# A change to a kernel

A Trainium2 kernel in Tile. Each change is traced through the code before it is run; then its result is given, and at the end why.

## The reference

~~~python
import numpy as np
def setup_inputs():
    B, S, D = 8, 8192, 512
    return {
        "x": np.random.randn(B, S, D).astype(np.float32),
        "lengths": np.random.randint(16, S, size=(B,)).astype(np.int64),
        "w": np.random.randn(D, D).astype(np.float32),
    }
def reference(x, lengths, w):
    B, S, D = x.shape
    pos = np.arange(S)[None, :, None]
    mask = (pos < lengths[:, None, None]).astype(np.float32)
    masked = x * mask
    cs = np.cumsum(masked, axis=1)
    midpoints = (lengths // 2).clip(0)
    b_idx = np.arange(B)
    mid_features = cs[b_idx, midpoints, :]
    return np.matmul(mid_features[:, None, :], w).squeeze(1).astype(np.float32)
import numpy as _np_drawn
_drawn = setup_inputs
def setup_inputs():
    _np_drawn.random.seed(118111574)
    return _drawn()
~~~

## The kernel

This version passes the check below.

~~~python
from contextlib import ExitStack
import concourse.bass as bass
import concourse.tile as tile
from concourse import mybir
from concourse._compat import with_exitstack
F32 = mybir.dt.float32
I32 = mybir.dt.int32
ALU = mybir.AluOpType
ds = bass.ds
P = 128
@with_exitstack
def kernel_body(
    ctx: ExitStack,
    tc: tile.TileContext,
    x: bass.AP,
    lengths: bass.AP,
    w: bass.AP,
    out: bass.AP,
):
    nc = tc.nc
    ctx.enter_context(nc.allow_non_contiguous_dma(reason="lengths"))
    B, S, D = x.shape
    G = 4
    BLK = P * G
    NB = S // 2 // BLK
    KC = D // P
    STEP = 32
    xf = x.rearrange("b s d -> (b s) d")
    lens_words = lengths.tensor.reshape([B]).bitcast(I32).ap().rearrange("(o t) -> o t", o=1)
    ctx.enter_context(tc.tile_critical(no_gpsimd_drain=True))
    def sb(name, shape, dt=F32):
        return ctx.enter_context(nc.sbuf_tensor(name, shape, dt))
    def ps(name, shape):
        return ctx.enter_context(nc.psum_tensor(name, shape, F32))
    def sem(name):
        return tc.alloc_semaphore(name)
    xt = sb("xt", [P, 2, NB, G, D])
    rem = sb("rem", [P, B, G, D])
    wt = sb("wt", [P, KC, D])
    lens = sb("lens", [P, 2 * B], I32)
    cnt = sb("cnt", [P, B], I32)
    cap = sb("cap", [P, B], I32)
    row = sb("row", [P, 1], I32)
    mask = sb("mask", [P, B, B])
    sel = sb("sel", [P, 2 * B - 1])
    zero = sb("zero", [1, D])
    fold_i = sb("fold_i", [P, B], I32)
    fold = sb("fold", [P, B])
    s_sb = sb("s_sb", [P, D])
    mf_sb = sb("mf_sb", [P, KC, B])
    o_sb = sb("o_sb", [P, P])
    s_ps = ps("s_ps", [P, D])
    mf_ps = ps("mf_ps", [P, D])
    o_ps = ps("o_ps", [P, D])
    s_full = [[sem(f"full{b}_{k}") for k in range(NB)] for b in range(B)]
    s_rem = [[sem(f"rem{b}_{k}") for k in range(3)] for b in range(B)]
    s_free = [sem(f"free{b}") for b in range(B)]
    s_w, s_len, s_out = sem("w"), sem("len"), sem("out")
    s_pool, s_dve, s_pe = sem("pool"), sem("dve"), sem("pe")
    def counts(eng):
        regs = [eng.alloc_register(f"n_{eng.engine.name}_{i}") for i in range(2 * B)]
        eng.load(regs, lens_words)
        for b in range(B):
            length, n = regs[2 * b], regs[2 * b + 1]
            eng.reg_alu(n, length, 1, ALU.logical_shift_right)
            eng.reg_alu(n, n, 1, ALU.add)
            eng.reg_alu(n, n, length, ALU.min)
        return regs[1::2], regs[0]
    def whole_blocks(eng, n, body, k=0):
        if k < NB:
            with eng.If_cmp(n, BLK * (k + 1), "IS_GE"):
                body(k)
                whole_blocks(eng, n, body, k + 1)
    DVE_SEL, DVE_MASK = 3, 12
    block = ctx.enter_context(nc.Block(no_gpsimd_drain=True))
    @block.sync
    def _(sp):
        ns, t = counts(sp)
        def wait_free(b, k):
            if b >= 0:
                with sp.If_cmp(ns[b], BLK * (k + 1), "IS_GE"):
                    sp.wait_ge(s_free[b], k + 1)
                with sp.Else():
                    wait_free(b - 2, k)
        for b in range(B):
            def load_block(k):
                wait_free(b - 2, k)
                sp.dma_start(
                    out=xt[:, b % 2, k],
                    in_=x[b, k * BLK:(k + 1) * BLK].rearrange("(p g) d -> p g d", g=G),
                ).then_inc(s_full[b][k], 16)
            whole_blocks(sp, ns[b], load_block)
        def rows(b, first, count):
            return xf[ds(sp.snap(first) + b * S, count)]
        sp.wait_ge(s_pool, 1)
        for b in range(B):
            base = sp.alloc_register(f"base{b}")
            sp.reg_alu(t, ns[b], 256, ALU.bitwise_and)
            with sp.If_cmp(t, 1, "IS_GE"):
                sp.reg_alu(base, ns[b], ~(2 * 256 - 1), ALU.bitwise_and)
                sp.dma_start(
                    out=rem[:, b, 0:2],
                    in_=rows(b, base, 256).rearrange("(p g) d -> p g d", g=2),
                ).then_inc(s_rem[b][0], 16)
            sp.reg_alu(t, ns[b], 128, ALU.bitwise_and)
            with sp.If_cmp(t, 1, "IS_GE"):
                sp.reg_alu(base, ns[b], ~(2 * 128 - 1), ALU.bitwise_and)
                sp.dma_start(out=rem[:, b, 2], in_=rows(b, base, 128)).then_inc(s_rem[b][1], 16)
            sp.reg_alu(t, ns[b], 127, ALU.bitwise_and)
            sp.reg_alu(base, ns[b], ~127, ALU.bitwise_and)
            def load_last(lo, hi):
                if hi - lo == STEP:
                    sp.dma_start(out=rem[:hi, b, 3], in_=rows(b, base, hi)).then_inc(s_rem[b][2], 16)
                    return
                mid = (lo + hi) // 2
                with sp.If_cmp(t, mid, "IS_GT"):
                    load_last(mid, hi)
                with sp.Else():
                    load_last(lo, mid)
            with sp.If_cmp(t, 1, "IS_GE"):
                load_last(0, 128)
        sp.wait_ge(s_dve, DVE_MASK + 3)
        for j in range(0, 4, 2):
            sp.dma_start(out=out[:, j * P:(j + 1) * P], in_=o_sb[32 * j:32 * j + B]).then_inc(s_out, 16)
        sp.wait_ge(s_out, 64)
    @block.scalar
    def _(act):
        act.dma_start(out=lens[:], in_=lens_words.to_broadcast((P, 2 * B))).then_inc(s_len, 16)
        act.dma_start(out=wt[:], in_=w.rearrange("(kc p) d -> p kc d", p=P)).then_inc(s_w, 16)
        act.wait_ge(s_dve, DVE_MASK + 3)
        for j in range(1, 4, 2):
            act.dma_start(out=out[:, j * P:(j + 1) * P], in_=o_sb[32 * j:32 * j + B]).then_inc(s_out, 16)
    @block.gpsimd
    def _(pool):
        pool.memset(rem[:, :, 3], 0.0).then_inc(s_pool, 1)
        pool.iota(row[:], pattern=[[0, 1]], base=0, channel_multiplier=1)
        pool.iota(fold_i[:], pattern=[[-1, B]], base=128, channel_multiplier=1).then_inc(s_pool, 1)
    @block.vector
    def _(dve):
        done = 0
        def step(do, *args, **kw):
            nonlocal done
            if done:
                dve.wait_ge(s_dve, done)
            do(*args, **kw).then_inc(s_dve, 1)
            done += 1
        step(dve.memset, zero[:], 0.0)
        step(dve.memset, sel[:], 0.0)
        step(dve.memset, sel[:, B - 1:B], 1.0)
        assert done == DVE_SEL
        step(dve.memset, mask[:], 0.0)
        step(dve.memset, o_ps[:, :P], 0.0)
        dve.wait_ge(s_len, 16)
        step(dve.tensor_scalar, out=cnt[:], in0=lens[:, ::2], scalar1=1, scalar2=None,
             op0=ALU.logical_shift_right)
        step(dve.tensor_scalar, out=cap[:], in0=cnt[:], scalar1=1, scalar2=None, op0=ALU.add)
        step(dve.tensor_tensor, out=cnt[:], in0=cap[:], in1=lens[:, ::2], op=ALU.min)
        step(dve.tensor_scalar, out=cap[:], in0=cnt[:], scalar1=127, scalar2=None,
             op0=ALU.bitwise_and)
        dve.wait_ge(s_pool, 2)
        step(dve.tensor_tensor, out=mask[:].rearrange("p a b -> p (a b)")[:, ::B + 1], in0=cap[:],
             in1=row[:].to_broadcast((P, B)), op=ALU.is_gt)
        step(dve.tensor_scalar, out=cnt[:], in0=fold_i[:], scalar1=31, scalar2=None,
             op0=ALU.bitwise_and)
        step(dve.tensor_scalar, out=fold[:], in0=cnt[:], scalar1=0, scalar2=None, op0=ALU.is_equal)
        assert done == DVE_MASK
        dve.wait_ge(s_pe, 1)
        step(dve.tensor_copy, out=s_sb[:], in_=s_ps[:])
        dve.wait_ge(s_pe, 2)
        step(dve.tensor_copy, out=mf_sb[:].rearrange("p a b -> p (a b)"), in_=mf_ps[:, :KC * B])
        dve.wait_ge(s_pe, 3)
        step(dve.tensor_copy, out=o_sb[:], in_=o_ps[:, :P])
    @block.tensor
    def _(pe):
        ns, t = counts(pe)
        def add(j, weights, rows):
            return pe.matmul(s_ps[32 * j:32 * j + weights.shape[-1]], lhsT=weights, rhs=rows,
                             start=False, stop=False, skip_group_check=True,
                             tile_position=(0, 32 * j))
        pe.wait_ge(s_dve, DVE_SEL)
        for j in range(4):
            pe.matmul(s_ps[32 * j:32 * j + 32], lhsT=zero[:, :32], rhs=zero[:],
                      start=True, stop=False, skip_group_check=True, tile_position=(0, 32 * j))
        for b in range(B):
            one = sel[:, B - 1 - b:2 * B - 1 - b]
            def add_block(k):
                pe.wait_ge(s_full[b][k], 16)
                for j in range(G):
                    mm = add(j, one, xt[:, b % 2, k, j])
                mm.then_inc(s_free[b], 1)
            whole_blocks(pe, ns[b], add_block)
        pe.wait_ge(s_dve, DVE_MASK)
        for b in range(B):
            one = sel[:, B - 1 - b:2 * B - 1 - b]
            pe.reg_alu(t, ns[b], 256, ALU.bitwise_and)
            with pe.If_cmp(t, 1, "IS_GE"):
                pe.wait_ge(s_rem[b][0], 16)
                for j in range(2):
                    add(j, one, rem[:, b, j])
            pe.reg_alu(t, ns[b], 128, ALU.bitwise_and)
            with pe.If_cmp(t, 1, "IS_GE"):
                pe.wait_ge(s_rem[b][1], 16)
                add(2, one, rem[:, b, 2])
            pe.reg_alu(t, ns[b], 127, ALU.bitwise_and)
            with pe.If_cmp(t, 1, "IS_GE"):
                pe.wait_ge(s_rem[b][2], 16)
                add(3, mask[:, b], rem[:, b, 3])
        for j in range(4):
            mm = pe.matmul(s_ps[32 * j:32 * j + 32], lhsT=zero[:, :32], rhs=zero[:],
                           start=False, stop=True, skip_group_check=True,
                           tile_position=(0, 32 * j))
        mm.then_inc(s_pe, 1)
        pe.wait_ge(s_dve, DVE_MASK + 1)
        for kc in range(KC):
            mm = pe.matmul(mf_ps[:, kc * B:(kc + 1) * B], lhsT=s_sb[:, kc * P:(kc + 1) * P],
                           rhs=fold[:], start=True, stop=True)
        mm.then_inc(s_pe, 1)
        pe.wait_ge(s_dve, DVE_MASK + 2)
        pe.wait_ge(s_w, 16)
        for kc in range(KC):
            for j in range(4):
                mm = pe.matmul(o_ps[32 * j:32 * j + B, :P], lhsT=mf_sb[:, kc],
                               rhs=wt[:, kc, j * P:(j + 1) * P],
                               start=(kc == 0), stop=(kc == KC - 1), tile_position=(0, 32 * j))
        mm.then_inc(s_pe, 1)
_INS = ['x', 'lengths', 'w']
_OUTS = [((8, 512), 'float32')]
def kernel(**inputs):
    import numpy as _np
    import concourse.bacc as _bacc
    import concourse.tile as _tile
    from concourse import mybir as _mybir
    from concourse.bass_utils import run_bass_kernel_spmd as _run
    nc = _bacc.Bacc("TRN2", target_bir_lowering=False, num_devices=1)
    arrays, args = {}, []
    for name in _INS:
        a = _np.ascontiguousarray(inputs[name])
        if a.dtype.kind in "iu":
            a = a.astype(_np.int64)
        arrays[f"in_{name}_dram"] = a
        args.append(nc.dram_tensor(f"in_{name}_dram", a.shape, _mybir.dt.from_np(a.dtype), kind="ExternalInput").ap())
    for i, (shape, dtype) in enumerate(_OUTS):
        dt = _mybir.dt.from_np(_np.dtype(dtype))
        args.append(nc.dram_tensor(f"out_{i}_dram", shape, dt, kind="ExternalOutput").ap())
    with _tile.TileContext(nc) as tc:
        kernel_body(tc, *args)
    r = _run(nc, [arrays], core_ids=[0])
    got = tuple(r.results[0][f"out_{i}_dram"] for i in range(len(_OUTS)))
    return got[0]
~~~

## The check

Each version is built for the chip and then run in the instruction-level simulator with its race detector on. The run must end, and the outputs must be finite and agree with the reference within bounds. A version can fail by a data race, a semaphore race, a deadlock, NaN or inf, wrong values, a read of memory that it has not written, or a refusal by the build. The simulator fills memory that was never written with NaN and refuses most reads of bytes that still belong to an earlier tile. Tile gives a tile its slot at its first write; tiles of one tag take their slots in the order in which the code first writes them, while other ready work may be reordered; a deadlock over slots is found when the kernel is built.

## Change 1, to the kernel above

~~~diff
--- before.py
+++ after.py
@@ -24,7 +24,8 @@
     BLK = P * G
     NB = S // 2 // BLK
     KC = D // P
-    STEP = 32
+    PARTS = [(256, 0, 2), (128, 1, 4), (64, 3, 8)]
+    LAST = (7, 8)
     xf = x.rearrange("b s d -> (b s) d")
     lens_words = lengths.tensor.reshape([B]).bitcast(I32).ap().rearrange("(o t) -> o t", o=1)
     ctx.enter_context(tc.tile_critical(no_gpsimd_drain=True))
@@ -40,8 +41,12 @@
     lens = sb("lens", [P, 2 * B], I32)
     cnt = sb("cnt", [P, B], I32)
     cap = sb("cap", [P, B], I32)
-    row = sb("row", [P, 1], I32)
-    mask = sb("mask", [P, B, B])
+    pid = sb("pid", [P, 1], I32)
+    tmp = sb("tmp", [P, 1], I32)
+    bits = sb("bits", [P, 1], I32)
+    thr_i = sb("thr_i", [P, G], I32)
+    thr = sb("thr", [P, G], I32)
+    mask = sb("mask", [P, B * (G * B + 1)])
     sel = sb("sel", [P, 2 * B - 1])
     zero = sb("zero", [1, D])
     fold_i = sb("fold_i", [P, B], I32)
@@ -53,29 +58,38 @@
     mf_ps = ps("mf_ps", [P, D])
     o_ps = ps("o_ps", [P, D])
     s_full = [[sem(f"full{b}_{k}") for k in range(NB)] for b in range(B)]
-    s_rem = [[sem(f"rem{b}_{k}") for k in range(3)] for b in range(B)]
+    s_rem = [sem(f"rem{b}") for b in range(B)]
     s_free = [sem(f"free{b}") for b in range(B)]
     s_w, s_len, s_out = sem("w"), sem("len"), sem("out")
-    s_pool, s_dve, s_pe = sem("pool"), sem("dve"), sem("pe")
-    def counts(eng):
-        regs = [eng.alloc_register(f"n_{eng.engine.name}_{i}") for i in range(2 * B)]
-        eng.load(regs, lens_words)
-        for b in range(B):
-            length, n = regs[2 * b], regs[2 * b + 1]
-            eng.reg_alu(n, length, 1, ALU.logical_shift_right)
-            eng.reg_alu(n, n, 1, ALU.add)
-            eng.reg_alu(n, n, length, ALU.min)
-        return regs[1::2], regs[0]
+    s_pool, s_dve, s_pe, s_act = sem("pool"), sem("dve"), sem("pe"), sem("act")
+    class Counts:
+        def __init__(self, eng):
+            self.eng = eng
+            self.t = eng.alloc_register(f"t_{eng.engine.name}")
+            self.regs = []
+        def __getitem__(self, b):
+            while len(self.regs) <= b:
+                eng, t = self.eng, self.t
+                i = len(self.regs)
+                n = eng.alloc_register(f"n_{eng.engine.name}_{i}")
+                eng.load(t, lens_words[:, 2 * i:2 * i + 1])
+                eng.reg_alu(n, t, 1, ALU.logical_shift_right)
+                eng.reg_alu(n, n, 1, ALU.add)
+                eng.reg_alu(n, n, t, ALU.min)
+                self.regs.append(n)
+            return self.regs[b]
     def whole_blocks(eng, n, body, k=0):
         if k < NB:
             with eng.If_cmp(n, BLK * (k + 1), "IS_GE"):
                 body(k)
                 whole_blocks(eng, n, body, k + 1)
-    DVE_SEL, DVE_MASK = 3, 12
+    POOL_REM = 1 + B
+    DVE_SEL, DVE_MASK = 3, 28
     block = ctx.enter_context(nc.Block(no_gpsimd_drain=True))
     @block.sync
     def _(sp):
-        ns, t = counts(sp)
+        ns = Counts(sp)
+        t = ns.t
         def wait_free(b, k):
             if b >= 0:
                 with sp.If_cmp(ns[b], BLK * (k + 1), "IS_GE"):
@@ -92,49 +106,58 @@
             whole_blocks(sp, ns[b], load_block)
         def rows(b, first, count):
             return xf[ds(sp.snap(first) + b * S, count)]
-        sp.wait_ge(s_pool, 1)
-        for b in range(B):
-            base = sp.alloc_register(f"base{b}")
-            sp.reg_alu(t, ns[b], 256, ALU.bitwise_and)
-            with sp.If_cmp(t, 1, "IS_GE"):
-                sp.reg_alu(base, ns[b], ~(2 * 256 - 1), ALU.bitwise_and)
-                sp.dma_start(
-                    out=rem[:, b, 0:2],
-                    in_=rows(b, base, 256).rearrange("(p g) d -> p g d", g=2),
-                ).then_inc(s_rem[b][0], 16)
-            sp.reg_alu(t, ns[b], 128, ALU.bitwise_and)
-            with sp.If_cmp(t, 1, "IS_GE"):
-                sp.reg_alu(base, ns[b], ~(2 * 128 - 1), ALU.bitwise_and)
-                sp.dma_start(out=rem[:, b, 2], in_=rows(b, base, 128)).then_inc(s_rem[b][1], 16)
-            sp.reg_alu(t, ns[b], 127, ALU.bitwise_and)
-            sp.reg_alu(base, ns[b], ~127, ALU.bitwise_and)
+        sp.wait_ge(s_pool, POOL_REM)
+        base = sp.alloc_register("base")
+        for b in range(B):
+            for count, first, step in PARTS:
+                sp.reg_alu(t, ns[b], count, ALU.bitwise_and)
+                with sp.If_cmp(t, 1, "IS_GE"):
+                    sp.reg_alu(base, ns[b], ~(2 * count - 1), ALU.bitwise_and)
+                    sp.dma_start(
+                        out=rem[first::step, b],
+                        in_=rows(b, base, count).rearrange("(p g) d -> p g d", g=G),
+                    ).then_inc(s_rem[b], 16)
+                with sp.Else():
+                    sp.sem_inc(s_rem[b], 16)
+            sp.reg_alu(t, ns[b], 63, ALU.bitwise_and)
+            sp.reg_alu(base, ns[b], ~63, ALU.bitwise_and)
             def load_last(lo, hi):
-                if hi - lo == STEP:
-                    sp.dma_start(out=rem[:hi, b, 3], in_=rows(b, base, hi)).then_inc(s_rem[b][2], 16)
+                if hi - lo == 1:
+                    sp.dma_start(
+                        out=rem[LAST[0]::LAST[1], b, :hi],
+                        in_=rows(b, base, 16 * hi).rearrange("(g p) d -> p g d", p=16),
+                    ).then_inc(s_rem[b], 16)
                     return
                 mid = (lo + hi) // 2
-                with sp.If_cmp(t, mid, "IS_GT"):
+                with sp.If_cmp(t, 16 * mid, "IS_GT"):
                     load_last(mid, hi)
                 with sp.Else():
                     load_last(lo, mid)
             with sp.If_cmp(t, 1, "IS_GE"):
-                load_last(0, 128)
+                load_last(0, 4)
+            with sp.Else():
+                sp.sem_inc(s_rem[b], 16)
         sp.wait_ge(s_dve, DVE_MASK + 3)
         for j in range(0, 4, 2):
             sp.dma_start(out=out[:, j * P:(j + 1) * P], in_=o_sb[32 * j:32 * j + B]).then_inc(s_out, 16)
         sp.wait_ge(s_out, 64)
     @block.scalar
     def _(act):
+        act.dma_start(out=wt[:], in_=w.rearrange("(kc p) d -> p kc d", p=P)).then_inc(s_w, 16)
         act.dma_start(out=lens[:], in_=lens_words.to_broadcast((P, 2 * B))).then_inc(s_len, 16)
-        act.dma_start(out=wt[:], in_=w.rearrange("(kc p) d -> p kc d", p=P)).then_inc(s_w, 16)
+        act.wait_ge(s_dve, DVE_MASK)
+        act.wait_ge(s_pe, 1)
+        act.copy(s_sb[:, D // 2:], s_ps[:, D // 2:]).then_inc(s_act, 1)
         act.wait_ge(s_dve, DVE_MASK + 3)
         for j in range(1, 4, 2):
             act.dma_start(out=out[:, j * P:(j + 1) * P], in_=o_sb[32 * j:32 * j + B]).then_inc(s_out, 16)
     @block.gpsimd
     def _(pool):
-        pool.memset(rem[:, :, 3], 0.0).then_inc(s_pool, 1)
-        pool.iota(row[:], pattern=[[0, 1]], base=0, channel_multiplier=1)
+        pool.iota(pid[:], pattern=[[0, 1]], base=0, channel_multiplier=1)
+        pool.iota(thr_i[:], pattern=[[128, G]], base=0, channel_multiplier=1)
         pool.iota(fold_i[:], pattern=[[-1, B]], base=128, channel_multiplier=1).then_inc(s_pool, 1)
+        for b in range(B):
+            pool.memset(rem[:, b], 0.0).then_inc(s_pool, 1)
     @block.vector
     def _(dve):
         done = 0
@@ -150,29 +173,44 @@
         assert done == DVE_SEL
         step(dve.memset, mask[:], 0.0)
         step(dve.memset, o_ps[:, :P], 0.0)
+        dve.wait_ge(s_pool, 1)
+        step(dve.tensor_scalar, out=thr_i[:], in0=thr_i[:], scalar1=3, scalar2=None,
+             op0=ALU.logical_shift_right)
+        step(dve.memset, bits[:], 0)
+        for value, first, every in [(c, f, e) for c, f, e in PARTS] + [(63, *LAST)]:
+            step(dve.tensor_scalar, out=tmp[:], in0=pid[:], scalar1=every - 1, scalar2=None,
+                 op0=ALU.bitwise_and)
+            step(dve.tensor_scalar, out=tmp[:], in0=tmp[:], scalar1=first, scalar2=value,
+                 op0=ALU.is_equal, op1=ALU.mult)
+            step(dve.tensor_tensor, out=bits[:], in0=bits[:], in1=tmp[:], op=ALU.add)
+        step(dve.tensor_scalar, out=tmp[:], in0=tmp[:], scalar1=1, scalar2=None, op0=ALU.is_ge)
+        step(dve.tensor_tensor, out=thr[:], in0=thr_i[:], in1=tmp[:].to_broadcast((P, G)),
+             op=ALU.mult)
+        step(dve.tensor_scalar, out=fold_i[:], in0=fold_i[:], scalar1=31, scalar2=None,
+             op0=ALU.bitwise_and)
+        step(dve.tensor_scalar, out=fold[:], in0=fold_i[:], scalar1=0, scalar2=None,
+             op0=ALU.is_equal)
         dve.wait_ge(s_len, 16)
         step(dve.tensor_scalar, out=cnt[:], in0=lens[:, ::2], scalar1=1, scalar2=None,
              op0=ALU.logical_shift_right)
         step(dve.tensor_scalar, out=cap[:], in0=cnt[:], scalar1=1, scalar2=None, op0=ALU.add)
         step(dve.tensor_tensor, out=cnt[:], in0=cap[:], in1=lens[:, ::2], op=ALU.min)
-        step(dve.tensor_scalar, out=cap[:], in0=cnt[:], scalar1=127, scalar2=None,
-             op0=ALU.bitwise_and)
-        dve.wait_ge(s_pool, 2)
-        step(dve.tensor_tensor, out=mask[:].rearrange("p a b -> p (a b)")[:, ::B + 1], in0=cap[:],
-             in1=row[:].to_broadcast((P, B)), op=ALU.is_gt)
-        step(dve.tensor_scalar, out=cnt[:], in0=fold_i[:], scalar1=31, scalar2=None,
-             op0=ALU.bitwise_and)
-        step(dve.tensor_scalar, out=fold[:], in0=cnt[:], scalar1=0, scalar2=None, op0=ALU.is_equal)
+        step(dve.tensor_tensor, out=cap[:], in0=cnt[:], in1=bits[:].to_broadcast((P, B)),
+             op=ALU.bitwise_and)
+        step(dve.tensor_tensor,
+             out=mask[:].rearrange("p (b q) -> p b q", b=B)[:, :, 0:G * B:B],
+             in0=cap[:].unsqueeze(2).to_broadcast((P, B, G)),
+             in1=thr[:].unsqueeze(1).to_broadcast((P, B, G)), op=ALU.is_gt)
         assert done == DVE_MASK
         dve.wait_ge(s_pe, 1)
-        step(dve.tensor_copy, out=s_sb[:], in_=s_ps[:])
+        step(dve.tensor_copy, out=s_sb[:, :D // 2], in_=s_ps[:, :D // 2])
         dve.wait_ge(s_pe, 2)
         step(dve.tensor_copy, out=mf_sb[:].rearrange("p a b -> p (a b)"), in_=mf_ps[:, :KC * B])
         dve.wait_ge(s_pe, 3)
         step(dve.tensor_copy, out=o_sb[:], in_=o_ps[:, :P])
     @block.tensor
     def _(pe):
-        ns, t = counts(pe)
+        ns = Counts(pe)
         def add(j, weights, rows):
             return pe.matmul(s_ps[32 * j:32 * j + weights.shape[-1]], lhsT=weights, rhs=rows,
                              start=False, stop=False, skip_group_check=True,
@@ -191,25 +229,12 @@
             whole_blocks(pe, ns[b], add_block)
         pe.wait_ge(s_dve, DVE_MASK)
         for b in range(B):
-            one = sel[:, B - 1 - b:2 * B - 1 - b]
-            pe.reg_alu(t, ns[b], 256, ALU.bitwise_and)
-            with pe.If_cmp(t, 1, "IS_GE"):
-                pe.wait_ge(s_rem[b][0], 16)
-                for j in range(2):
-                    add(j, one, rem[:, b, j])
-            pe.reg_alu(t, ns[b], 128, ALU.bitwise_and)
-            with pe.If_cmp(t, 1, "IS_GE"):
-                pe.wait_ge(s_rem[b][1], 16)
-                add(2, one, rem[:, b, 2])
-            pe.reg_alu(t, ns[b], 127, ALU.bitwise_and)
-            with pe.If_cmp(t, 1, "IS_GE"):
-                pe.wait_ge(s_rem[b][2], 16)
-                add(3, mask[:, b], rem[:, b, 3])
-        for j in range(4):
-            mm = pe.matmul(s_ps[32 * j:32 * j + 32], lhsT=zero[:, :32], rhs=zero[:],
-                           start=False, stop=True, skip_group_check=True,
-                           tile_position=(0, 32 * j))
+            pe.wait_ge(s_rem[b], 16 * (len(PARTS) + 1))
+            for j in range(G):
+                at = (b * G + j) * B
+                mm = add(j, mask[:, at:at + B], rem[:, b, j])
         mm.then_inc(s_pe, 1)
+        pe.wait_ge(s_act, 1)
         pe.wait_ge(s_dve, DVE_MASK + 1)
         for kc in range(KC):
             mm = pe.matmul(mf_ps[:, kc * B:(kc + 1) * B], lhsT=s_sb[:, kc * P:(kc + 1) * P],
~~~

### Trace

**1. Hunks.**
- `STEP` gives way to `PARTS` (count, first partition, stride) and `LAST = (7, 8)`.
- `row` goes; `pid`, `tmp`, `bits`, `thr_i`, `thr` arrive; `mask` becomes [128, 264].
- `s_rem` becomes one semaphore per batch; `s_act` is new; `Counts` loads lengths lazily; `POOL_REM = 9`, `DVE_MASK = 28`.
- Sync: remainder DMAs write strided partitions of `rem`; untaken branches do `sp.sem_inc(s_rem[b], 16)`.
- Scalar: `wt` and `lens` DMAs swap; new `act.copy` of `s_ps[:, 256:]` into `s_sb`.
- GpSimd: three iotas, then eight memsets of `rem[:, b]`.
- Vector: builds `bits`, `thr`, `fold`, `mask`; its copy of `s_ps` shrinks to columns 0–255.
- Tensor: unconditional remainder matmuls; the closing `stop=True` matmuls go; new `pe.wait_ge(s_act, 1)`.

**2. Lazy registers.** Could `ns[b]` first be evaluated inside an untaken `If`? `whole_blocks(sp, ns[b], load_block)` evaluates it as an argument, at top level. `wait_free` touches only b−2 and lower, already loaded. All loads into `t` finish before the remainder loop reuses it. The tensor side has the same call shape. Closed.

**3. Counts.** Vector steps: 3, two memsets (5), shift and `bits` memset (7), 4×3 loop steps (19), `is_ge` and `thr` (21), two `fold` steps (23), three count steps (26), `cap` and `mask` (28). `DVE_MASK = 28` agrees. The copies raise `s_dve` to 29, 30, 31, matching +1, +2, +3. `s_pool` reaches 1 + 8 = 9, so `sp.wait_ge(s_pool, POOL_REM)` places every remainder DMA after all memsets of `rem`. No deadlock from these.

**4. Remainder layout.** Partitions: 0::2 gives 64 (×4 = 256 rows), 1::4 gives 32 (128 rows), 3::8 gives 16 (64 rows), 7::8 gives 16 (16·hi rows). The sets are disjoint and cover 128. Take n = 1000: block 0 covers rows 0–511; bit 256 loads from 1000 & ~511 = 512; bit 128 from 768; bit 64 from 896; t = 40, base = 960. `load_last`: 40 > 32, not 40 > 48, so hi = 3, rows 960–1007. n ≤ 4096, so over-reads stay inside the batch's 8192 rows. Skipped parts read as memset zeros.

**5. Mask.** After the loop `tmp` holds 63 on partitions 7 mod 8; `is_ge` turns that into 1. `thr_i` = (128g + p) >> 3 = 16g + p//8, the row index under `"(g p) d -> p g d"`. On the tail partitions the mask is (n & 63) > row; elsewhere (n & bit) > 0. Written element (b, g) sits at 33b + 8g. The window starts at `at` = 32b + 8g, so the element lands at column b. Could another entry fall in the window? Entry (b, g−1) sits at at + b − 8, below it; (b, g+1) at at + b + 8, above it; (b−1, 3) at 33b − 9, below 32b for b ≤ 7; (b+1, 0) at 33b + 33, beyond 32b + 31. Largest read index is 255 < 264. The rest is zero from `dve.memset(mask[:], 0.0)`. The arithmetic holds.

**6. Shared `s_rem[b]`.** Four contributions of 16, each from a DMA or from the `Else` increment, and one wait at `16 * (len(PARTS) + 1)` = 64. Can partial increments meet it? Only the full total reaches 64, and no smaller wait exists. Whether the builder accepts sequencer increments on a DMA semaphore, or partition-strided DMA destinations such as `rem[first::step, b]`, the Trainium skill does not say; it states only that a DMA takes partitions from dim 0, which these patterns respect. That remains an open risk of refusal.

**7. GpSimd iotas.** Only the third iota carries `.then_inc(s_pool, 1)`; `pid` and `thr_i` have none. The vector engine reads both after `dve.wait_ge(s_pool, 1)`. Each Q7 core writes its own 16 partitions in all three instructions, in queue order, and the third completes only when all cores have finished. This is a lesser, possible concern. In-place vector steps each wait on `s_dve ≥ done`.

**8. Removed closing matmuls.** The removed branches carried the `s_rem` waits, replaced in step 6. The removed zero matmuls carried `stop=True` and the `s_pe` increment; the increment now rides on the last remainder matmul (b = 7, j = 3), and matmuls complete in program order. All 128 partitions of `s_ps` are still written by the opening `start=True` matmuls. On the chip the last-matmul flag changes nothing; the accumulating matmuls carry `skip_group_check=True`. How the simulator treats a group never stopped is not visible in the printed lines.

**9. The split evacuation of `s_ps`.** `s_ps` is [128, 512] fp32: 2048 bytes per partition, exactly one PSUM bank. Two engines now read it.
- Scalar: `act.wait_ge(s_dve, DVE_MASK)`, `act.wait_ge(s_pe, 1)`, then `act.copy(s_sb[:, D // 2:], s_ps[:, D // 2:])`: bytes 1024–2047, all four quadrants.
- Vector: `dve.wait_ge(s_pe, 1)`, the step's own wait for `s_dve ≥ 28`, then `tensor_copy` of `s_ps[:, :D // 2]`: bytes 0–1023, all four quadrants.

Does anything order them? The scalar wait is for 28, the mask step; the vector copy is step 29. The vector engine never waits on `s_act`; only the tensor engine does. Both copies are released by the same event, `s_pe` reaching 1. Everything lies inside `tile_critical`, so only the written semaphores apply. The Trainium skill, "PSUM — Partial Sum Buffer", states that two engines on one bank and quadrant at once collide, ScalarE read against VectorE read included, even on disjoint columns, and that guarding must go by bank rather than address. The two reads are therefore an unordered PSUM bank conflict, independent of the lengths.

**10. Downstream.** The `mf_ps` matmuls wait on `s_act ≥ 1` and `s_dve ≥ 29`, so both halves of `s_sb` are written before they are read, and the halves are disjoint. `pe.wait_ge(s_w, 16)` and `dve.wait_ge(s_len, 16)` use separate semaphores, so the DMA swap is harmless. Output DMAs still wait for 31.

**11. Weighing.** Counts, layout and mask close. The missing order in step 9 holds on every schedule and every input: nothing separates the scalar and vector reads of the bank of `s_ps`. A build refusal over strided partitions or `sem_inc` would come earlier but rests on builder behaviour not shown; steps 7 and 8 are only possible. The forecast is a data race, reported as a PSUM bank conflict between `act.copy` and the vector `tensor_copy`.

Verdict before the run: it fails with a data race (chance of passing: 14 in 100).

### Result

The version failed with a data race.

~~~text
PsumBankConflict: PSUM bank conflict (core 0): DVE READ(s_ps) and the earlier Activation READ(s_ps) both use PSUM bank 0, partitions 0-31, and nothing orders them: the earlier instruction is Activation instruction #3 and engine DVE is only synchronized with Activation instructions through #0.
Prior Instruction I-1391 : ACT TensorCopy wait:S[pe]>=1 out=[dt.float32@s_sb_set+256:[[512, 128], [1, 256]]] in=[dt.float32@s_ps_set+256:[[512, 128], [1, 256]]]  update:S[act]++1
Current Instruction I-1469 : DVE TensorCopy wait:S[dve]>=28 out=[dt.float32@s_sb_set:[[512, 128], [1, 256]]] in=[dt.float32@s_ps_set:[[512, 128], [1, 256]]]  update:S[dve]++1
~~~

## Trying a fix

Step 9 found it: I-1391 is `act.copy` of `s_ps` from column 256, and I-1469 is the vector copy of columns 0–255, both in bank 0. The repair here orders them; `s_act` already signals completion of the scalar read, so the vector engine waits for it.

~~~diff
--- before.py
+++ after.py
@@ -204,4 +204,5 @@
         assert done == DVE_MASK
         dve.wait_ge(s_pe, 1)
+        dve.wait_ge(s_act, 1)
         step(dve.tensor_copy, out=s_sb[:, :D // 2], in_=s_ps[:, :D // 2])
         dve.wait_ge(s_pe, 2)
~~~

The vector read now follows completion of the scalar read. No cycle arises: the scalar copy needs only `s_dve` at 28 and `s_pe` at 1, both reached before this wait. `s_act` has one increment, so its count stays right, and both column halves are still written. The copies no longer overlap in time. A wrong value or unfinished-group complaint later in the run remains a small risk. Chance of passing: 90 in 100.

The patched version passed the check.

The patched version passed, so the wait orders the two reads of `s_ps` and no later fault stops the simulated run; it was not run on a chip. The patch cures the fault. It keeps `act.copy` and the column split but gives up the overlap of the two copies. `mf_ps` and `o_ps` are each read by the vector engine alone, so no other evacuation needs the wait.

## Why change 1 failed

The rule stands in the Trainium skill, "PSUM — Partial Sum Buffer": two engines may not access one bank and quadrant at once, read against read and disjoint columns included. Before the change the vector engine alone read `s_ps`, placed after the matmuls by `dve.wait_ge(s_pe, 1)`.

On a chip. The same page reports status 1004 and mostly wrong data for readers that overlap in time (not run for this kernel).

The trace in hindsight. Step 9 decided it, naming the pair that the message reports.

One clause of step 6 is false: "it states only that a DMA takes partitions from dim 0". The Trainium skill, "DMA: Bandwidth & Descriptors", also asks for a dedicated DMA semaphore that is 0 at first DMA use; an `Else` increment ahead of the first DMA leaves `s_rem[b]` at 16 or more.

Steps 6 and 8 rested on unprinted builder and simulator behaviour. The patched version keeps `sp.sem_inc`, the strided `rem` destinations, the two iotas without an increment (step 7) and the group without `stop=True`. The build and the simulator accept them; on a chip they are not run.

To carry over. When a PSUM evacuation is split by columns between ScalarE and VectorE under hand-written semaphores, compute which bank and 32-partition quadrant each half touches. Halves in the same bank and quadrant need an order between the two copies, by a wait of one engine on the other, directly or through a third engine, even when both only read.
